# A change to a kernel

A Trainium2 kernel in raw Bass. Each change is traced through the code before it is run; then its result is given, and at the end why.

## The inputs

From the reference program:

~~~python
D_MODEL = 1024
BATCH = 1
SEQ = 128
DEPTH = 2
DEC_BATCH = 1
DEC_SEQ = 512
PAST_LEN = 128
GRID_W = 64
NORM_EPS = 1e-6
M_HEADS = 4
M_DH = 128
M_W = M_HEADS * M_DH
M_CHUNK = 64
G_HEADS = 4
G_DH = 128
G_W = G_HEADS * G_DH
G_CHUNK = 64
CONV_K = 5
A_HEADS = 8
A_KV = 2
A_DH = 64
A_GROUP = A_HEADS // A_KV
A_QW = A_HEADS * A_DH
A_KW = A_KV * A_DH
WINDOW = 128
A_BLOCK = 128
W_LEN = A_BLOCK + 2 * WINDOW
A_SCALE = A_DH ** -0.5
ROPE_BASE = 10000.0
P_HEADS = 8
P_NKEYS = 128
P_EXPERTS = P_NKEYS * P_NKEYS
P_DQ = 256
P_TOPK = 16
P_TOKBLOCK = 128
IN_SPLITS = (M_W, M_W, M_W, 2 * M_HEADS, 2 * M_HEADS, M_W,
             3 * G_W, 2 * G_HEADS, 2 * G_HEADS, G_W,
             A_QW, A_KW, A_KW, 3 * D_MODEL)
N_IN = sum(IN_SPLITS)
kernel_name = "hybrid_mlstm_gdn_swa_peer_diffusion_step"
F32 = jnp.float32
~~~

The reference program's inputs, by name, type and shape:

~~~text
x_prompt: float32 [1, 128, 1024]
x_sample: float32 [1, 512, 1024]
state_mlstm_C: float32 [1, 2, 2, 4, 128, 128]
state_mlstm_n: float32 [1, 2, 2, 4, 128]
state_mlstm_m: float32 [1, 2, 2, 4]
state_gdn_S: float32 [1, 2, 2, 4, 128, 128]
cache_attn_k: float32 [1, 2, 128, 2, 64]
cache_attn_v: float32 [1, 2, 128, 2, 64]
c: float32 [1, 1024]
c_ctx: float32 [1024]
ada_w: float32 [2, 1024, 6144]
ada_b: float32 [2, 6144]
norm1_g: float32 [2, 1024]
norm2_g: float32 [2, 1024]
w_in: float32 [2, 1024, 7968]
m_ig_b: float32 [2, 2, 4]
m_fg_b: float32 [2, 2, 4]
m_norm_g: float32 [2, 512]
g_conv_w: float32 [2, 5, 1536]
g_A_log: float32 [2, 2, 4]
g_dt_bias: float32 [2, 2, 4]
g_norm_g: float32 [2, 128]
a_qnorm_g: float32 [2, 64]
a_knorm_g: float32 [2, 64]
a_sink: float32 [2, 8]
w_br_m: float32 [2, 512, 1024]
w_br_g: float32 [2, 512, 1024]
w_br_a: float32 [2, 512, 1024]
w_out: float32 [2, 1024, 1024]
p_wq: float32 [2, 1024, 2048]
p_keys: float32 [2, 8, 2, 128, 128]
p_u: float32 [2, 16384, 1024]
p_v: float32 [2, 16384, 1024]
~~~

## The kernel

This version passes the check below. Parts that the changes do not touch are left out, as marked.

~~~python
import itertools
import math
import numpy as np
import concourse.bass as bass
from concourse import mybir
from contextlib import ExitStack, contextmanager
P = 128
DM = 1024
KD = DM // P
DEPTH = 2
NT = 5
TOK = NT * P
NH = 4
DH = 128
EPS = 1e-6
O_MQ, O_MK, O_MV, O_MI, O_MO = 0, 512, 1024, 1536, 1552
# ... lines 17 to 69 left out
    before = np.where(col >= row, 0.0, -BIG)
    after = np.where(col <= row, 0.0, -BIG)
# ... lines 72 to 76 left out
def program(nc, A, outs, scratch):
# ... lines 78 to 87 left out
    V, S, G = nc.vector, nc.scalar, nc.gpsimd
# ... lines 89 to 93 left out
    with top:
        def sb(scope, name, shape, dt=f32):
            return scope.enter_context(nc.sbuf_tensor(name, shape, dt))
        def sem(name):
            s = stage_scope[-1].enter_context(nc.semaphore(name))
            stage_sems.append(s)
            return s
# ... lines 101 to 114 left out
        pb = [top.enter_context(nc.psum_tensor(f"pb{i}", [P, 512], f32)) for i in range(8)]
        x = sb(top, "x", [P, NT, DM])
        ident = sb(top, "identity", [P, P])[:, :]
# ... lines 118 to 124 left out
        v4 = lambda a: a.rearrange("p (h s) -> p h s", h=4)
        def dram_cols(w, l, o, n):
            return w[l, :, o:o + n].rearrange("(k p) n -> p k n", p=P)
        chain_sem, chain_at = {}, {}
        def chain(name, eng):
            if name not in chain_sem:
                chain_sem[name], chain_at[name] = sem(f"{name}_chain"), 0
            def link(ins):
                chain_at[name] += 1
                ins.then_inc(chain_sem[name], 1)
                eng.wait_ge(chain_sem[name], chain_at[name])
            return link
        with stage():
            s_con = sem("constants_in")
            s_x = sem("x_in")
            s_cd = sem("cond_in")
            s_sil = sem("cond_done")
            s_lb = sem("base_cleared")
            with nc.Block() as block:
                @block.sync
                def _(sp):
                    sp.dma_start(ident[:, :], A["consts"][:, COFF["ident"][0]:COFF["ident"][0] + P]).then_inc(s_con, 16)
# ... lines 147 to 160 left out
        hT = hS = con = ones = lev = levT = sel = yT = alpha = betar = cols = decbc = None
        def layer(l):
            nonlocal hT, hS, con, ones, lev, levT, sel, yT, alpha, betar, cols, decbc
            with stage():
                stage_modulation(l)
            with ExitStack() as mix:
# ... lines 167 to 170 left out
                hS = [sb(mix, f"hS_{n}", [P, KD, TOK], f32r) for n in ("hi", "lo")]
# ... lines 172 to 174 left out
                cols = sb(mix, "cols", [P, NT, 4, 16])
                decbc = sb(mix, "decbc", [P, NT, 16])
                for b, build in enumerate((stage_mlstm, stage_deltanet, stage_attention)):
                    yT[b] = sb(mix, f"yT{b}", [P, 4, TOK])
                    with stage():
                        build(l)
# ... lines 181 to 188 stand in the diff
            return last
        def stage_modulation(l):
            ada_in = [sem(f"ada_in{k}") for k in range(KD)]
            ada_b_in, ada_done, mod_done, mod_out, s_sq, s_ms, s_rt, s_rs = [sem("ada_" + n) for n in (
                "bias_in", "product", "mod_done", "mod_out", "squared", "mean_square", "root", "rstd")]
            NCH = 4
            with ExitStack() as st:
                W = sb(st, "adaW", [P, KD, NCH * 512])
# ... lines 197 to 200 left out
                rows = lambda n: slice(32 * n, 32 * n + 2)
                with nc.Block() as block:
                    @block.sync
                    def _(sp):
                        for k in range(KD):
# ... lines 206 to 249 left out
        def norm_first(l, h, AB, proj_sems, chunks, Wb, Ws, ahead):
            s_in, s_mul, s_h, s_tr, s_evA, s_evV, con_in = [sem("nrm_" + n) for n in ("in", "mul", "h", "tr", "evA", "evV", "con_in")]
            w_in, w_hi, w_lo = proj_sems[0], proj_sems[1], proj_sems[2]
            with nc.Block() as block:
                @block.sync
                def _(sp):
# ... lines 256 to 259 left out
                    sp.dma_start(Wb[0][:, :, :], dram_cols(w, l, o, CW)).then_inc(w_in[0], 16)
# ... lines 261 to 263 left out
                    sp.dma_start(Wb[1][:, :, :], dram_cols(w, l, o, CW)).then_inc(w_in[1], 16)
                    sp.wait_ge(con_in, 16)
                @block.gpsimd
                def _(pool):
                    ahead["gpsimd"](pool)
                    pool.wait_ge(w_hi, 1)
                    G.tensor_tensor(Ws[0][1][:, :, :], Wb[0][:, :, :], Ws[0][0][:, :, :], ALU.subtract).then_inc(w_lo, 1)
                @block.scalar
                def _(act):
                    act.wait_ge(w_in[0], 16)
                    S.activation(Ws[0][0][:, :, :], Wb[0][:, :, :], ACT.Copy).then_inc(w_hi, 1)
                    for t in range(NT):
                        for j in range(2):
                            act.wait_ge(s_tr, 2 * t + j + 1)
                            S.activation(hS[0][:, 4 * j:4 * j + 4, t * P:(t + 1) * P], v4(pb[2 * (t % 2) + j][:, :]), ACT.Copy).then_inc(s_evA, 1)
                @block.vector
                def _(dve):
                    dve.wait_ge(s_in, 64)
                    for t in range(NT + 1):
# ... lines 283 to 288 left out
                        if t >= 1:
                            for j in range(2):
                                dve.wait_ge(s_evA, 2 * t - 1 + j)
                                part = (slice(None), slice(4 * j, 4 * j + 4), slice((t - 1) * P, t * P))
                                V.tensor_tensor(hS[1][part], v4(pb[2 * ((t - 1) % 2) + j][:, :]), hS[0][part], ALU.subtract).then_inc(s_evV, 1)
# ... lines 294 to 303 left out
        def gate_rows(l, scope, rowbuf):
            (r_w, r_wz, r_wc, r_clr, r_small, r_p1, r_p2, r_absz, r_exp, r_one, r_ln, r_ea, r_sg, r_mm, r_em, r_ai0, r_ai,
             r_wk0, r_wk, r_dsel, r_dec, r_tr, r_col, r_mout) = [sem("row_" + n) for n in (
# ... lines 307 to 310 left out
            w16s = [sb(scope, f"w16{n}", [P, 2, KD, 16], f32r) for n in ("hi", "lo")]
            w1, w2 = [[sb(scope, f"w{j}{n}", [P, KD, P], f32r) for n in ("hi", "lo")] for j in (1, 2)]
# ... lines 313 to 319 left out
            def sync(sp):
                for j, o in enumerate((O_MI, O_GA)):
                    sp.dma_start(w16[:, j, :, :], dram_cols(A["w_in"], l, o, 16)).then_inc(r_w, 16)
# ... lines 323 to 339 left out
            def gpsimd(pool):
                link = chain("pool", pool)
                G.memset(small[:, :], 0.0).then_inc(r_clr, 1)
                for w in (w1, w2):
                    for half in w:
                        G.memset(half[:, :, :].bitcast(f32), 0.0).then_inc(r_wz, 1)
# ... lines 346 to 349 left out
                for q in range(4):
                    d, isg = q // 2, q % 2
                    for j in range(2):
                        lo = w16s[j][:, isg, :, 4 * d:4 * d + 4]
                        hi = w16s[j][:, isg, :, 8 + 4 * d:12 + 4 * d]
                        soft, other = (lo, hi) if isg else (hi, lo)
                        G.tensor_copy(w1[j][:, :, 32 * q:32 * q + 4], soft).then_inc(r_wc, 1)
                        G.tensor_copy(w2[j][:, :, 32 * q:32 * q + 4], other).then_inc(r_wc, 1)
            def tensor_at(pe, i):
                if i == 0:
                    pe.wait_ge(r_wc, 16)
                    for j, (w, done) in enumerate(((w1, r_p1), (w2, r_p2))):
                        for k2, (o, n) in enumerate(HALVES):
                            product(pb[4 + 2 * j + k2][:, 0:n], lambda a, k: w[a][:, k, :], lambda a, k: hS[a][:, k, o:o + n], KD).then_inc(done, 1)
# ... lines 364 to 450 left out
                    V.tensor_copy(cols[:, t, :, :].rearrange("p j (q h) -> p j q h", q=4), src).then_inc(r_col, 1)
            return dict(sync=sync, gpsimd=gpsimd), dict(sync_after=sync_after, tensor_at=tensor_at, scalar=scalar, vector=vector)
        CW = 256
        def weight_buffers(scope, name, n_raw=3):
            return ([sb(scope, f"{name}_W{i}", [P, KD, CW]) for i in range(n_raw)],
# ... lines 456 to 465 stand in the diff
            def run(l, Wb, Ws):
                n_raw = len(Wb)
                with nc.Block() as block:
                    @block.sync
                    def _(sp):
                        if "sync" in beside:
                            beside["sync"](sp)
# ... lines 473 to 490 stand in the diff
                        if "tensor" in beside:
                            beside["tensor"](pe)
# ... lines 493 to 517 stand in the diff
                            if on_act[i]:
                                act.wait_ge(done, i + 1)
                                for out, a, b in pieces:
                                    src = pb[i % nb][:, a:b] if len(out.shape) == 2 else pb[i % nb][:, a:b].rearrange("p (h s) -> p h s", s=P)
                                    last = S.activation(out, src, ACT.Copy, scale=func) if isinstance(func, float) else S.activation(out, src, func)
                                last.then_inc(evA, 1)
                            if "scalar" in beside:
# ... lines 525 to 530 stand in the diff
                            if not on_act[i]:
                                dve.wait_ge(done, i + 1)
                                for out, a, b in pieces:
                                    src = pb[i % nb][:, a:b] if len(out.shape) == 2 else pb[i % nb][:, a:b].rearrange("p (h s) -> p h s", s=P)
                                    last = V.tensor_scalar(out, src, func, None, ALU.mult)
                                last.then_inc(evV, 1)
            return run
        FT, BT = (0, 1, 2, 3, 4), (0, 4, 3, 2, 1)
        def stage_mlstm(l):
            ada_in = [sem(f"ada_in{b}") for b in range(4)]
            ada_b_in, ada_done, ada_sum, ada_gain, ada_out = [sem("ada_" + n) for n in ("bias_in", "product", "bias_added", "gained", "out")]
            (m_st_in, m_zero, m_kt, m_ktev, m_D, m_KQ, m_dm, m_E, m_S, m_inter, m_is, m_intra, m_num, m_kw, m_upd, m_C, m_out, m_O) = [
                sem("m_" + n) for n in ("state_in", "zeroed", "k_transposed", "k_tokens", "D", "KQ", "masked", "E", "S", "inter",
                                        "inter_scaled", "intra", "num", "k_weighted", "update", "C", "state_out", "O")]
            with ExitStack() as st:
# ... lines 546 to 548 left out
                v1 = sb(st, "m_v1", [P, NT, 4, DH + 1])
                rowbuf = sb(st, "m_rows", [P, 7, TOK])
                mo = rowbuf[:, 0:4, :].rearrange("p j s -> p (j s)").rearrange("p (t e) -> p t e", t=NT)
                chunks = [(A["w_in"], o + CW * j) for o in (O_MQ, O_MK, O_MV, O_MO) for j in range(2)]
# ... lines 553 to 559 left out
                with ExitStack() as wst:
                    ahead, beside = gate_rows(l, wst, rowbuf)
                    Wb, Ws = weight_buffers(wst, "m", 2)
                    proj_sems = project_sems("mproj")
                    AB = rowbuf[:, :, :].rearrange("p j s -> p (j s)")[:, 0:4 * DM].rearrange("p (j g d) -> p j g d", j=2, g=2)
                    norm_first(l, h, AB, proj_sems, chunks, Wb, Ws, ahead)
                    project("mproj", chunks, jobs, beside, 4, proj_sems)(l, Wb, Ws)
                kt = sb(st, "m_k", [P, NT, 4, DH])
                O = sb(st, "m_O", [P, NT, 512])
                with ExitStack() as sc:
                    C = [[sb(sc, f"m_C{g}{d}", [P, 4, DH + 1]) for d in range(2)] for g in range(2)]
# ... lines 571 to 587 left out
                    with nc.Block() as block:
                        @block.sync
                        def _(sp):
# ... lines 591 to 597 left out
                            for d in range(2):
                                sp.dma_start(C[1][d][:, :, 0:DH], A["state_mlstm_C"][0, l, d, :, :, :].rearrange("h d e -> d h e")).then_inc(m_st_in, 16)
                                sp.dma_start(C[1][d][:, :, DH], A["state_mlstm_n"][0, l, d, :, :].rearrange("h d -> d h"),
                                             allow_slow_non_contiguous=True).then_inc(m_st_in, 16)
                            sp.wait_ge(m_C, 2)
                            for d in range(2):
                                sp.dma_start(new_C[0, l, d, :, :, :].rearrange("h d e -> d h e"), C[0][d][:, :, 0:DH]).then_inc(m_out, 16)
                                sp.dma_start(new_n[0, l, d, :, :].rearrange("h d -> d h"), C[0][d][:, :, DH],
                                             allow_slow_non_contiguous=True).then_inc(m_out, 16)
                            for g in range(1, 4):
                                load_modulation(g)
                            sp.wait_ge(ada_sum, 16)
                            sp.wait_ge(ada_gain, 4)
                            for j in range(4):
                                sp.dma_start(modd[:, 2 * DM:].rearrange("r (g j n) -> j r g n", g=4, j=4)[j], mod[quarter(j), :, :]).then_inc(ada_out, 16)
                            sp.wait_ge(m_out, 64)
# ... lines 614 to 627 stand in the diff
                                if u >= 2:
                                    pool.wait_ge(m_upd, u - 1)
                                G.tensor_tensor(kw[d][:, :, :], kt[:, c, :, :],
                                                cols[:, c, 1, 8 * d:8 * d + 4, None].to_broadcast([P, 4, DH]), ALU.mult).then_inc(m_kw, 1)
                        @block.tensor
                        def _(pe):
                            def modulation(g):
                                if g:
                                    pe.wait_ge(ada_sum, 4 * g)
                                for k in range(KD):
                                    if k % 2 == 0:
                                        pe.wait_ge(ada_in[k // 2], 16 * (g + 1))
                                    for j in range(4):
                                        last = mm(bM[quarter(j), 0:CW], condT[:, k, :], Wm[k // 2][:, k % 2, CW * j:CW * j + CW], start=(k == 0), stop=(k == KD - 1))
                                last.then_inc(ada_done, 1)
                            for t in range(NT):
                                if t >= 2:
                                    pe.wait_ge(m_ktev, t - 1)
                                for h in range(4):
                                    last = tr(pb[6 + t % 2][:, h * P:(h + 1) * P], kT[:, h, sl(t)], ident)
                                last.then_inc(m_kt, 1)
                            pe.wait_ge(m_zero, 1)
# ... lines 650 to 698 left out
                        def _(act):
                            for t in range(NT):
                                act.wait_ge(m_kt, t + 1)
                                S.activation(kt[:, t, :, :], v4(pb[6 + t % 2][:, :]), ACT.Copy).then_inc(m_ktev, 1)
# ... lines 703 to 716 left out
                        def _(dve):
                            link = chain("dve", dve)
                            for p in range(NT):
                                for d in range(2):
# ... lines 721 to 723 left out
                                    V.tensor_tensor(v4(E[d][:, :]), v4(bD[d][:, :]), mask[:, None, :].to_broadcast([P, 4, P]), ALU.min).then_inc(m_dm, 1)
# ... lines 725 to 745 left out
                                if p:
# ... lines 747 to 750 left out
                                    for j in range(4):
                                        V.tensor_tensor(mod[quarter(j), g, :], bM[quarter(j), 0:CW], mod[quarter(j), g, :], ALU.add).then_inc(ada_sum, 1)
# ... lines 753 to 767 left out
        def finish_mixer(which, l, O, gate, gain, width):
            s_in, s_gg, s_sq, s_ms, s_rt, s_y, s_tr, s_ev = [sem(f"fin_{n}") for n in (
# ... lines 770 to 825 left out
        def stage_attention(l):
# ... lines 827 to 831 left out
            with ExitStack() as st:
# ... lines 833 to 930 left out
                with ExitStack() as sc_:
# ... lines 932 to 935 left out
                    lo = (0, 1, 1, 2, 3)
                    hi = (0, 2, 3, 4, 4)
# ... lines 938 to 940 left out
                    with nc.Block() as block:
# ... lines 942 to 993 left out
                        def _(dve):
                            link = chain("dve", dve)
                            def mask(t):
# ... lines 997 to 1010 left out
                                V.tensor_tensor(mx[:, b, 1, :], sink[:, :], mx[:, b, 0, :], ALU.subtract).then_inc(a_df, 1)
                                dve.wait_ge(a_df, t + 1)
                                V.tensor_scalar(mx[:, b, 0, :], mx[:, b, 0, :], -1.0, None, ALU.mult).then_inc(a_nm, 1)
                            def o_evac(t):
                                dve.wait_ge(a_ot, t + 1)
                                V.tensor_copy(yT[2][:, :, t * P:(t + 1) * P], v4(pb[7][:, :])).then_inc(a_oe, 1)
# ... lines 1017 to 1031 left out
                        def _(act):
                            for t in range(NT):
# ... lines 1034 to 1040 left out
                                for h in range(AH):
                                    i = 8 * t + h
                                    act.wait_ge(a_pt, i + 1)
                                    if i >= 2:
                                        act.wait_ge(a_pv, i - 1)
                                    S.activation(pT[:, h % 2, 0:nk[t]], pb[4 + h % 2][:, 0:nk[t]], ACT.Copy).then_inc(a_pe, 1)
        NLEV = 7
        CH = 12
        TPAD = TOK + 6
# ... lines 1050 to 1058 stand in the diff
                "At_level", "X", "X_copied", "Y", "kvw", "W", "W_copied", "vn", "vn_copied", "inter", "inter_scaled", "intra", "O", "update",
                "S", "state_out")]
            with ExitStack() as st:
                O = sb(st, "g_O", [P, NT, 512])
                tokens = st.enter_context(ExitStack())
                qkv = sb(tokens, "g_qkv", [P, CH, TPAD])
# ... lines 1065 to 1070 left out
                with ExitStack() as cst:
# ... lines 1072 to 1076 left out
                    def clear_pads(pool):
                        for o, n in ((0, 2), (P + 2, 2), (TPAD - 2, 2)):
                            last = G.memset(qkv[:, :, o:o + n], 0.0)
# ... lines 1080 to 1116 left out
                with ExitStack() as cst:
# ... lines 1118 to 1122 left out
                    with nc.Block() as block:
                        @block.gpsimd
                        def _(pool):
# ... lines 1126 to 1129 left out
                            G.memset(coef[0:4, 0:1], float(DH)).then_inc(g_eps, 1)
                            G.memset(coef[0:4, 1:2], DH * EPS).then_inc(g_eps, 1)
                            G.memset(pick[:, 7:8], 1.0).then_inc(g_eps, 1)
                        @block.scalar
                        def _(act):
# ... lines 1135 to 1142 left out
                            for i in range(NT):
                                act.wait_ge(g_ktr, i + 1)
                                S.activation(vt[:, i, :], pb[6 + i % 2][:, :], ACT.Copy).then_inc(g_vte, 1)
                        @block.vector
                        def _(dve):
                            V.tensor_copy(spread[:, :, :], ident[0:8, 0:8, None].to_broadcast([8, 8, P])).then_inc(g_sp, 1)
# ... lines 1149 to 1158 left out
                        def _(pe):
# ... lines 1160 to 1164 left out
                            for i in range(2 * NT):
                                t, o = i % NT, (8, 4)[i // NT]
                                if i == NT:
                                    pe.wait_ge(g_sp, 1)
# ... lines 1169 to 1187 left out
                both = (0, 1)
                with ExitStack() as sc:
                    buf = lambda n: [sb(sc, f"g_{n}{d}", [P, 512]) for d in both]
                    EX, AM, AtW, Tv, Tt, QE, kb, vb, kd, it = [buf(n) for n in ("EX", "AM", "AtW", "Tv", "Tt", "QE", "kb", "vb", "kd", "it")]
                    St = [[sb(sc, f"g_S{g}{d}", [P, 512]) for d in both] for g in both]
                    bai = sb(sc, "g_bai", [P, NT, 16])
                    bk = [[pb[4 * d + i] for i in range(4)] for d in both]
                    bc = lambda a: a[:, None, :].to_broadcast([P, 4, P])
                    lvl = lambda d, j: bc((levT if d else lev)[:, j, :])
                    lvlT = lambda d, j: bc((lev if d else levT)[:, j, :])
                    with nc.Block() as block:
                        @block.sync
                        def _(sp):
                            for d in both:
                                sp.dma_start(v4(St[1][d][:, :]), A["state_gdn_S"][0, l, d, :, :, :].rearrange("h d e -> d h e")).then_inc(g_st_in, 16)
                            sp.wait_ge(g_S, 2)
                            for d in both:
                                sp.dma_start(new_S[0, l, d, :, :, :].rearrange("h d e -> d h e"), v4(St[0][d][:, :])).then_inc(g_out, 16)
                            sp.wait_ge(g_out, 32)
                        @block.gpsimd
                        def _(pool):
                            for d in both:
                                G.memset(St[0][d][:, :], 0.0)
                            G.memset(O[:, :, :], 0.0).then_inc(g_zero, 1)
                            G.tensor_tensor(bai[:, :, :], cols[:, :, 0, :], cols[:, :, 3, :], ALU.mult).then_inc(g_bai, 1)
                            pool.wait_ge(g_bai, 1)
                            for p in range(NT):
                                for d in both:
# ... lines 1216 to 1218 left out
                                    k3, v3 = v4(kt[:, c, :]), v4(vt[:, c, :])
                                    w = lambda a: a[:, :, None].to_broadcast([P, 4, DH])
                                    G.tensor_tensor(v4(kb[d][:, :]), k3, bai[:, c, r:r + 4, None].to_broadcast([P, 4, DH]), ALU.mult)
                                    G.tensor_tensor(v4(vb[d][:, :]), v3, cols[:, c, 3, r:r + 4, None].to_broadcast([P, 4, DH]), ALU.mult)
                                    G.tensor_tensor(v4(kd[d][:, :]), k3, cols[:, c, 1, r:r + 4, None].to_broadcast([P, 4, DH]), ALU.mult).then_inc(g_kb, 1)
                                for j in range(1, NLEV):
# ... lines 1225 to 1231 stand in the diff
                                        G.tensor_tensor(v4(AM[d][:, :]), v4(AtW[d][:, :]), lvlT(d, j), ALU.mult).then_inc(g_atm, 1)
                        @block.tensor
                        def _(pe):
                            pe.wait_ge(g_zero, 1)
                            for p in range(NT):
                                for d in both:
                                    u, c = 2 * p + d, tile(d, p)
                                    r = slice(64 * d + 32, 64 * d + 64)
# ... lines 1240 to 1253 left out
                                for d in both:
# ... lines 1255 to 1258 left out
                                    for h in range(4):
                                        last = tr(B[3][:, sl(h)], Tv[d][:, sl(h)], ident)
                                    last.then_inc(g_ket, 1)
                                for d in both:
                                    u, B = 2 * p + d, bk[d]
                                    pe.wait_ge(g_A, u + 1)
                                    for h in range(4):
                                        last = tr(B[0][:, sl(h)], AM[d][:, sl(h)], ident)
                                    last.then_inc(g_at, 1)
                                for j in range(1, NLEV):
                                    for d in both:
# ... lines 1270 to 1276 stand in the diff
                                    for d in both:
# ... lines 1278 to 1283 stand in the diff
                                            last = mm(B[3][:, sl(h)], EX[d][:, sl(h)], Tt[d][:, sl(h)], start=True, stop=True)
                                        last.then_inc(g_Y, 1)
                                for d in both:
                                    u, B = 2 * p + d, bk[d]
                                    pe.wait_ge(g_T, 14 * p + 2 * (NLEV - 1) + d + 1)
                                    pe.wait_ge(g_kb, u + 1)
# ... lines 1290 to 1294 left out
                                for d in both:
# ... lines 1296 to 1315 left out
                        def _(act):
                            for p in range(NT):
# ... lines 1318 to 1320 left out
                                for d in both:
                                    act.wait_ge(g_at, 2 * p + d + 1)
                                    S.activation(AtW[d][:, :], bk[d][0][:, :], ACT.Copy).then_inc(g_atc, 1)
                                for j in range(1, NLEV):
                                    for d in both:
                                        act.wait_ge(g_X, 12 * p + 2 * (j - 1) + d + 1)
                                        S.activation(EX[d][:, :], bk[d][1][:, :], ACT.Copy).then_inc(g_Xc, 1)
                                for d in both:
                                    u, c, B = 2 * p + d, tile(d, p), bk[d]
                                    act.wait_ge(g_W, u + 1)
                                    S.activation(AtW[d][:, :], B[1][:, :], ACT.Copy, scale=-1.0).then_inc(g_Wc, 1)
# ... lines 1332 to 1340 left out
                        def _(dve):
                            link = chain("dve", dve)
                            for p in range(NT):
                                for d in both:
                                    dve.wait_ge(g_D, 2 * p + d + 1)
                                    V.tensor_tensor(v4(EX[d][:, :]), v4(bk[d][0][:, :]), bc(K("maskB" if d else "maskF")), ALU.min).then_inc(g_dm, 1)
                                for d in both:
# ... lines 1348 to 1351 left out
                                    V.tensor_tensor(Tv[d][:, :], EX[d][:, :], B[1][:, :], ALU.mult).then_inc(g_QE, 1)
                                for d in both:
                                    u, c, B = 2 * p + d, tile(d, p), bk[d]
                                    dve.wait_ge(g_ket, u + 1)
                                    for h in range(4):
                                        last = V.scalar_tensor_tensor(out=AM[d][:, sl(h)], in0=B[3][:, sl(h)], scalar=cols[:, c, 3, 8 * d + 4 + h:8 * d + 5 + h],
                                                                      in1=K("strictF" if d else "strictB"), op0=ALU.mult, op1=ALU.mult)
                                    last.then_inc(g_A, 1)
# ... lines 1360 to 1367 stand in the diff
                                for j in range(1, NLEV):
                                    for d in both:
                                        B = bk[d]
                                        dve.wait_ge(g_Y, 12 * p + 2 * (j - 1) + d + 1)
                                        if j < NLEV - 1:
                                            V.tensor_tensor(Tv[d][:, :], Tv[d][:, :], B[2][:, :], ALU.subtract)
                                        V.tensor_tensor(Tt[d][:, :], Tt[d][:, :], B[3][:, :], ALU.subtract).then_inc(g_T, 1)
                                for d in both:
                                    u, B = 2 * p + d, bk[d]
                                    dve.wait_ge(g_vn, u + 1)
                                    V.tensor_copy(Tv[d][:, :], B[2][:, :]).then_inc(g_vnc, 1)
                                for d in both:
# ... lines 1380 to 1385 left out
                                    V.tensor_tensor(O[:, c, :], O[:, c, :], it[d][:, :], ALU.add).then_inc(g_O, 1)
# ... lines 1387 to 1400 left out
        def stage_merge(l):
            e_w, e_wb = [[sem(f"e_{n}{i}") for i in range(2)] for n in ("gate_w_in", "branch_w_in")]
            (e_hi, e_lo, e_gt, e_g, e_b, e_sg, e_pr, e_ad, e_tr, e_mhi, e_mlo, e_o, e_om, e_x) = [sem("e_" + n) for n in (
# ... lines 1404 to 1406 left out
            with ExitStack() as st:
                mg = sb(st, "mg", [P, NT, DM])
                Wg = [sb(st, f"e_Wg{i}", [P, KD, CW]) for i in range(2)]
                Ws = [[sb(st, f"e_W{part}{i}", [P, KD, CW], f32r) for part in ("hi", "lo")] for i in range(2)]
# ... lines 1411 to 1416 left out
                with nc.Block() as block:
                    @block.sync
                    def _(sp):
                        for n in range(NG3 + QB):
                            if n >= 2:
                                sp.wait_ge(e_lo, n - 1)
                            if n < NG3:
                                sp.dma_start(Wg[n % 2][:, :, :], dram_cols(A["w_in"], l, O_GATE + CW * n, CW)).then_inc(e_w[n % 2], 16)
# ... lines 1425 to 1427 left out
                            else:
                                sp.dma_start(Wg[n % 2][:, :, :], dram_cols(A["w_out"], l, CW * (n - NG3), CW)).then_inc(e_w[n % 2], 16)
# ... lines 1430 to 1435 left out
                    def _(pe):
                        for n in range(NG3):
                            pe.wait_ge(e_lo, n + 1)
                            pe.wait_ge(e_wb[n % 2], 16 * (n // 2 + 1))
                            for t in range(NT):
# ... lines 1441 to 1444 left out
                                product(pb[2 * (i % 2)][:, 0:CW], lambda a, k: hS[a][:, k, ts], lambda a, k: Ws[n % 2][a][:, k, :], KD).then_inc(e_g, 1)
# ... lines 1446 to 1459 left out
                        for q in range(QB):
                            n = NG3 + q
                            pe.wait_ge(e_lo, n + 1)
                            for t in range(NT):
# ... lines 1464 to 1468 left out
                                product(pb[i % 2][:, 0:CW], lambda a, k: hS[a][:, k, t * P:(t + 1) * P], lambda a, k: Ws[n % 2][a][:, k, :], KD).then_inc(e_o, 1)
                    @block.scalar
                    def _(act):
                        def weights_hi(n):
                            act.wait_ge(e_w[n % 2], 16 * (n // 2 + 1))
                            if n >= 2:
                                act.wait_ge(*products_of(n - 2))
                            S.activation(Ws[n % 2][0][:, :, :], Wg[n % 2][:, :, :], ACT.Copy).then_inc(e_hi, 1)
                        weights_hi(0)
                        for n in range(NG3):
                            weights_hi(n + 1)
                            for t in range(NT):
# ... lines 1481 to 1484 left out
                                S.activation(sg[:, i % 4, :], pb[2 * (i % 2)][:, 0:CW], ACT.Sigmoid).then_inc(e_sg, 1)
                        for t in range(NT):
                            for j in range(2):
                                act.wait_ge(e_tr, 2 * t + j + 1)
                                S.activation(hS[0][:, 4 * j:4 * j + 4, t * P:(t + 1) * P], v4(pb[4 + 2 * (t % 2) + j][:, :]), ACT.Copy).then_inc(e_mhi, 1)
# ... lines 1490 to 1492 left out
                    def _(dve):
                        def weights_lo(n):
                            dve.wait_ge(e_hi, n + 1)
                            V.tensor_tensor(Ws[n % 2][1][:, :, :], Wg[n % 2][:, :, :], Ws[n % 2][0][:, :, :], ALU.subtract).then_inc(e_lo, 1)
                        weights_lo(0)
                        for n in range(NG3):
                            weights_lo(n + 1)
                            for t in range(NT):
# ... lines 1501 to 1503 left out
                                V.tensor_tensor(sg[:, i % 4, :], sg[:, i % 4, :], pb[2 * (i % 2) + 1][:, 0:CW], ALU.mult).then_inc(e_pr, 1)
                        for t in range(NT):
                            for j in range(2):
                                dve.wait_ge(e_mhi, 2 * t + j + 1)
                                sl_ = (slice(None), slice(4 * j, 4 * j + 4), slice(t * P, (t + 1) * P))
                                V.tensor_tensor(hS[1][sl_], v4(pb[4 + 2 * (t % 2) + j][:, :]), hS[0][sl_], ALU.subtract).then_inc(e_mlo, 1)
                        dve.wait_ge(e_gt, 32)
                        for q in range(QB):
                            if q < QB - 1:
                                weights_lo(NG3 + q + 1)
                            for t in range(NT):
# ... lines 1515 to 1520 left out
                                V.tensor_tensor(sg[:, i % 4, :], pb[i % 2][:, 0:CW], gt[:, min(t, 1), cw(q)], ALU.mult).then_inc(e_om, 1)
# ... lines 1522 to 1894 left out
~~~

## The check

Each version is built for the chip and then run in the instruction-level simulator with its race detector on. The run must end, and the outputs must be finite and agree with the reference within bounds. A version can fail by a data race, a semaphore race, a deadlock, NaN or inf, wrong values, a read of memory that it has not written, or a refusal by the build. The simulator fills memory that was never written with NaN and refuses most reads of bytes that still belong to an earlier tile. The race detector takes semaphore waits and drains, with what follows from them, as order. Queue order serves between TensorE's matmuls and transposes, except in the row-tile case below; on another engine it does not order a compute instruction's write after an earlier compute instruction's read, whatever the distance. It also counts as data races, when nothing orders them, two engines on one PSUM bank and 32-partition quadrant, reads included; two matmuls from different row tiles of one tiling mode into one bank and quadrant; and two Pool instructions in which different Q7 cores both read or both write the same 16 partitions, the cores being counted from each operand's start partition. A wait on an engine's compute instruction covers its earlier compute instructions. Most reads of SBUF or PSUM bytes last written under another tensor's name are refused, padding included.

## Change 1, to the kernel above

~~~diff
--- before.py
+++ after.py
@@ -181,8 +181,10 @@
                 with stage():
                     stage_merge(l)
             stage_peer(l)
-        def product(out, lhs, rhs, n_k):
+        def product(out, lhs, rhs, n_k, ready=None):
             for k in range(n_k):
+                if ready:
+                    ready(k)
                 mm(out, lhs(0, k), rhs(0, k), start=(k == 0), stop=False)
                 mm(out, lhs(0, k), rhs(1, k), start=False, stop=False)
                 last = mm(out, lhs(1, k), rhs(0, k), start=False, stop=(k == n_k - 1))
@@ -456,10 +458,12 @@
                     [[sb(scope, f"{name}_W{part}{i}", [P, KD, CW], f32r) for part in ("hi", "lo")] for i in range(2)])
         HALVES = ((0, 320), (320, 320))
         def project_sems(name):
-            return [sem(f"{name}_w_in{i}") for i in range(3)], *[sem(f"{name}_{n}") for n in ("w_hi", "w_lo", "product", "evac_act", "evac_dve")]
+            return [sem(f"{name}_w_in{i}") for i in range(3)], *[sem(f"{name}_{n}") for n in (
+                "w_hi", "w_lo", "product", "evac_act", "evac_dve", "first_in", "first_hi", "first_lo")]
         def project(name, chunks, jobs, beside=None, nb=8, begun=None):
             beside = beside or {}
-            in_, hi, lo, done, evA, evV = begun or project_sems(name)
+            in_, hi, lo, done, evA, evV, first_in, first_hi, first_lo = begun or project_sems(name)
+            base = 0 if begun else 1
             on_act = ["vector" in beside or j[5] in (ACT.Sigmoid, ACT.Silu) or i % 2 == 0 for i, j in enumerate(jobs)]
             act_before = [sum(on_act[:i]) for i in range(len(jobs) + 1)]
             last_job = {j[0]: i for i, j in enumerate(jobs)}
@@ -473,18 +477,25 @@
                         for n, (w, o) in enumerate(chunks):
                             if begun and n < 2:
                                 continue
-                            if n >= n_raw:
-                                sp.wait_ge(lo, n - n_raw + 1)
-                            sp.dma_start(Wb[n % n_raw][:, :, :], dram_cols(w, l, o, CW)).then_inc(in_[n % n_raw], 16)
+                            if n == n_raw and base:
+                                sp.wait_ge(first_lo, 2)
+                            elif n >= n_raw:
+                                sp.wait_ge(lo, n - n_raw + 1 - base)
+                            if n == 0:
+                                for j in range(2):
+                                    ks = slice(4 * j, 4 * j + 4)
+                                    sp.dma_start(Wb[0][:, ks, :], w[l, 512 * j:512 * j + 512, o:o + CW].rearrange("(k p) n -> p k n", p=P)).then_inc(first_in, 16)
+                            else:
+                                sp.dma_start(Wb[n % n_raw][:, :, :], dram_cols(w, l, o, CW)).then_inc(in_[n % n_raw], 16)
                         if "sync_after" in beside:
                             beside["sync_after"](sp)
                     @block.gpsimd
                     def _(pool):
                         if "gpsimd" in beside:
                             beside["gpsimd"](pool)
-                        for n in range(1 if begun else 0, len(chunks)):
+                        for n in range(1, len(chunks)):
                             W, (Wh, Wl) = Wb[n % n_raw], Ws[n % 2]
-                            pool.wait_ge(hi, n + 1)
+                            pool.wait_ge(hi, n + 1 - base)
                             G.tensor_tensor(Wl[:, :, :], W[:, :, :], Wh[:, :, :], ALU.subtract).then_inc(lo, 1)
                     @block.tensor
                     def _(pe):
@@ -493,25 +504,30 @@
                         for i, (n, kind, c, tokens, pieces, func) in enumerate(jobs):
                             if "tensor_at" in beside:
                                 beside["tensor_at"](pe, i)
-                            pe.wait_ge(lo, n + 1)
+                            if n or begun:
+                                pe.wait_ge(lo, n + 1 - base)
                             if i >= nb:
                                 pe.wait_ge(evA if on_act[i - nb] else evV,
                                            act_before[i - nb + 1] if on_act[i - nb] else i - nb + 1 - act_before[i - nb + 1])
+                            ready = (lambda k: pe.wait_ge(first_lo, k // 4 + 1) if k % 4 == 0 else None) if i == 0 and base else None
                             if kind == "rows":
-                                last = product(pb[i % nb][:, 0:CW], lambda a, k: hS[a][:, k, c * P:(c + 1) * P], lambda a, k: Ws[n % 2][a][:, k, :], KD)
+                                last = product(pb[i % nb][:, 0:CW], lambda a, k: hS[a][:, k, c * P:(c + 1) * P], lambda a, k: Ws[n % 2][a][:, k, :], KD, ready)
                             else:
                                 o, w = tokens
-                                last = product(pb[i % nb][:, 0:w], lambda a, k: Ws[n % 2][a][:, k, c * P:(c + 1) * P], lambda a, k: hS[a][:, k, o:o + w], KD)
+                                last = product(pb[i % nb][:, 0:w], lambda a, k: Ws[n % 2][a][:, k, c * P:(c + 1) * P], lambda a, k: hS[a][:, k, o:o + w], KD, ready)
                             last.then_inc(done, 1)
                     @block.scalar
                     def _(act):
                         def weights_hi(n):
-                            act.wait_ge(in_[n % n_raw], 16 * (n // n_raw + 1))
+                            act.wait_ge(in_[n % n_raw], 16 * (n // n_raw + 1 - (base if n % n_raw == 0 else 0)))
                             if n >= 2:
                                 act.wait_ge(done, last_job[n - 2] + 1)
                             S.activation(Ws[n % 2][0][:, :, :], Wb[n % n_raw][:, :, :], ACT.Copy).then_inc(hi, 1)
                         if not begun:
-                            weights_hi(0)
+                            for j in range(2):
+                                act.wait_ge(first_in, 32 if j else 16)
+                                ks = slice(4 * j, 4 * j + 4)
+                                S.activation(Ws[0][0][:, ks, :], Wb[0][:, ks, :], ACT.Copy).then_inc(first_hi, 1)
                         for i, (n, kind, c, tokens, pieces, func) in enumerate(jobs):
                             if n + 1 < len(chunks) and (i == 0 or jobs[i - 1][0] != n):
                                 weights_hi(n + 1)
@@ -525,6 +541,11 @@
                                 beside["scalar"](act, i)
                     @block.vector
                     def _(dve):
+                        if not begun:
+                            for j in range(2):
+                                dve.wait_ge(first_hi, j + 1)
+                                ks = slice(4 * j, 4 * j + 4)
+                                V.tensor_tensor(Ws[0][1][:, ks, :], Wb[0][:, ks, :], Ws[0][0][:, ks, :], ALU.subtract).then_inc(first_lo, 1)
                         if "vector" in beside:
                             beside["vector"](dve, evA)
                         for i, (n, kind, c, tokens, pieces, func) in enumerate(jobs):
@@ -614,14 +635,14 @@
                             sp.wait_ge(ada_out, 64)
                         @block.gpsimd
                         def _(pool):
+                            for d in range(2):
+                                G.memset(C[0][d][:, :, :], 0.0)
+                            G.memset(v1[:, :, :, DH:DH + 1], 1.0)
+                            G.memset(O[:, :, :], 0.0).then_inc(m_zero, 1)
                             for j in range(4):
                                 pool.dma_start(mod[quarter(j), :, :], A["ada_b"][l, None, 2 * DM:].rearrange("o (g j n) -> j o g n", g=4, j=4)[j].to_broadcast(
                                     [2, 4, CW])).then_inc(ada_b_in, 16)
                                 pool.dma_start(gain2[quarter(j), :], A["norm2_g"][l, None, CW * j:CW * j + CW].to_broadcast([2, CW])).then_inc(ada_b_in, 16)
-                            for d in range(2):
-                                G.memset(C[0][d][:, :, :], 0.0)
-                            G.memset(v1[:, :, :, DH:DH + 1], 1.0)
-                            G.memset(O[:, :, :], 0.0).then_inc(m_zero, 1)
                             for u, (p, d) in enumerate(units):
                                 c = tile(d, p)
                                 pool.wait_ge(m_ktev, NT)
@@ -1050,9 +1071,9 @@
         TCONV = TOK + 2
         def stage_deltanet(l):
             (g_cw, g_cwt, g_cwe, g_pad, g_eps, g_cv, g_si, g_sq, g_ss, g_sr, g_ri, g_rb, g_nr, g_ktr, g_kte, g_vte,
-             g_bai, g_sp) = [sem("g_" + n) for n in (
+             g_bai, g_sp, g_Ar, g_Tv0) = [sem("g_" + n) for n in (
                 "conv_w_in", "conv_w_transposed", "conv_w_evac", "pads_zeroed", "eps_set", "conv", "silu", "squared", "square_sum", "root",
-                "inverse_norm", "inverse_norm_spread", "normed", "kv_transposed", "k_evac", "v_evac", "beta_decay", "spread_set")]
+                "inverse_norm", "inverse_norm_spread", "normed", "kv_transposed", "k_evac", "v_evac", "beta_decay", "spread_set", "A_read", "Tv_begun")]
             (g_st_in, g_zero, g_D, g_KK, g_dm, g_E, g_QE, g_ket, g_A, g_at, g_atc, g_T, g_atm, g_X, g_Xc, g_Y, g_kb, g_W, g_Wc, g_vn, g_vnc,
              g_in, g_inc, g_it, g_O, g_up, g_S, g_out) = [sem("g_" + n) for n in (
                 "state_in", "zeroed", "D", "KK_QK", "masked", "E", "E_products", "KE_transposed", "A", "A_transposed", "At_copied", "T",
@@ -1225,7 +1246,7 @@
                                     for d in both:
                                         u = 2 * p + d
                                         if j == 1:
-                                            pool.wait_ge(g_T, 14 * p + d + 1)
+                                            pool.wait_ge(g_Ar, u + 1)
                                             pool.wait_ge(g_atc, u + 1)
                                         else:
                                             pool.wait_ge(g_X, 12 * p + 2 * (j - 2) + d + 1)
@@ -1270,7 +1291,10 @@
                                         B = bk[d]
                                         n = 12 * p + 2 * (j - 1) + d
                                         pe.wait_ge(g_atm, n + 1)
-                                        pe.wait_ge(g_T, 14 * p + 2 * (j - 1) + d + 1)
+                                        if j == 1:
+                                            pe.wait_ge(g_Tv0, 2 * p + d + 1)
+                                        else:
+                                            pe.wait_ge(g_T, 14 * p + 2 * (j - 1) + d + 1)
                                         for h in range(4):
                                             last = mm(B[1][:, sl(h)], AM[d][:, sl(h)], Tv[d][:, sl(h)], start=True, stop=True)
                                         last.then_inc(g_X, 1)
@@ -1278,6 +1302,8 @@
                                         B = bk[d]
                                         n = 12 * p + 2 * (j - 1) + d
                                         pe.wait_ge(g_Xc, n + 1)
+                                        if j == 1:
+                                            pe.wait_ge(g_T, 14 * p + d + 1)
                                         for h in range(4):
                                             if j < NLEV - 1:
                                                 mm(B[2][:, sl(h)], Tt[d][:, sl(h)], EX[d][:, sl(h)], start=True, stop=True)
@@ -1360,8 +1386,13 @@
                                 for d in both:
                                     u = 2 * p + d
                                     dve.wait_ge(g_A, u + 1)
-                                    link(V.tensor_tensor(v4(Tv[d][:, :]), v4(AM[d][:, :]), lvl(d, 0), ALU.mult))
-                                    link(V.tensor_tensor(v4(Tv[d][:, :]), bc(ident), v4(Tv[d][:, :]), ALU.subtract))
+                                    V.tensor_tensor(v4(Tv[d][:, :]), v4(AM[d][:, :]), lvl(d, 0), ALU.mult).then_inc(g_Ar, 1)
+                                for d in both:
+                                    u = 2 * p + d
+                                    dve.wait_ge(g_Ar, u + 1)
+                                    V.tensor_tensor(v4(Tv[d][:, :]), bc(ident), v4(Tv[d][:, :]), ALU.subtract).then_inc(g_Tv0, 1)
+                                for d in both:
+                                    u = 2 * p + d
                                     dve.wait_ge(g_atc, u + 1)
                                     link(V.tensor_tensor(v4(Tt[d][:, :]), v4(AtW[d][:, :]), lvlT(d, 0), ALU.mult))
                                     V.tensor_tensor(v4(Tt[d][:, :]), bc(ident), v4(Tt[d][:, :]), ALU.subtract).then_inc(g_T, 1)
~~~

### Trace

1. The diff, hunk by hunk.
 - `product` takes an optional `ready`, called before the three matmuls of each k.
 - `project_sems` adds `first_in`, `first_hi`, `first_lo`; `project` unpacks them and sets `base` (0 if `begun`, else 1).
 - Sync: chunk 0 becomes two DMAs into `Wb[0]`, k 0-3 and k 4-7, both on `first_in`; waits on `lo` shift by `base`.
 - Pool: the low-part loop starts at n = 1 and waits `hi >= n + 1 - base`.
 - Tensor: job 0 waits on `first_lo` through `ready`; other waits shift.
 - Scalar: two half copies into `Ws[0][0]` on `first_hi`; the `in_` counts shift.
 - Vector: two half subtractions into `Ws[0][1]` on `first_lo`.
 - mLSTM Pool: memsets move in front of the `mod`/`gain2` DMAs.
 - DeltaNet: new `g_Ar`, `g_Tv0`; the waits of Pool and PE at j = 1 change, and the Tv and Tt starts on Vector are split.

2. Unpacking. `project_sems` returns a list of three plus eight semaphores, 9 items: `w_hi, w_lo, product, evac_act, evac_dve, first_in, first_hi, first_lo` after the list. Nine names take them. `norm_first` reads only items 0, 1 and 2, unchanged. For `begun`, base = 0, and the Pool loop from 1 is what it was; chunk 0's `lo` comes from `norm_first`. The n = 0 DMA branch is skipped by `continue`. The counts agree.

3. Counts with base = 1, n_raw = 3.
 - Scalar: `weights_hi(1)` waits `in_[1] >= 16` and raises `hi` to 1. Pool at n = 1 waits `hi >= 1` and raises `lo` to 1. PE for n = 1 waits `lo >= 1`.
 - Sync at n = 3 waits `first_lo >= 2`, so Vector has read both halves of `Wb[0]`, and Scalar has too, through `first_hi`. At n = 4 it waits `lo >= 1`, the reader of `Wb[1]`.
 - n = 3 is the first DMA on `in_[0]`: Scalar waits 16*(1+1-1) = 16. n = 6 gives 32. n = 4 on `in_[1]` gives 32, as it should.
 - PE job 0: k = 0 waits `first_lo >= 1`, k = 4 waits 2. k 5-7 are covered by that. Jobs later in chunk 0 follow on the PE queue.
 No off-by-one and no cycle: sync, Scalar, Vector and PE form a straight chain for chunk 0.

4. Legality and first writers. The half DMA reads `w[l, 512j:512j+512, o:o+CW]` rearranged to [128, 4, 256], matching `Wb[0][:, ks, :]`; row 512j + 128k + p goes to k slot 4j + k, as in `dram_cols`. The Vector subtraction has two SBUF inputs with start partition 0 and an f32r output, the form already used in `stage_merge`. All 8 slots of both parts are written before PE reads them.

5. Do the two half DMAs keep the half waits sound? The lines are `sp.dma_start(Wb[0][:, ks, :], ...).then_inc(first_in, 16)` for j = 0 and j = 1, with no `sp.wait_ge` between. The consumer is `act.wait_ge(first_in, 32 if j else 16)`, followed by a copy of `Wb[0][:, ks, :]`. For j = 0 the wait is 16 while both DMAs can be in flight, and the semaphore can total 32. The Trainium skill, on DMA semaphores, says each DMA's engines finish independently, that completion is not FIFO per issuing engine, and that two DMAs in flight sharing a semaphore let an intermediate wait pass before the first has landed. With 16 increments from j = 0 and 16 from j = 1, the value 16 can be made of, for instance, 12 of the first and 4 of the second. The wait at 16 can thus be met by the increments of either DMA, and the half it guards may be absent.

6. Is anything else ordering them? Issuing both from SP gives no completion order. The wait of 32 for j = 1 is sound, since it takes every increment, but it comes after the first copy. The other in-flight loads on printed lines use `in_[n % n_raw]`, one per slot, or wait for the whole total, such as `dve.wait_ge(s_in, 64)`. The new wait has neither protection. It is reached in every `project` call without `begun`; the callers for the other mixers are in omitted lines, but the first-half machinery and the default `begun=None` exist for them, and only the mLSTM call prints `proj_sems`.

7. mLSTM Pool move. The memsets touch `C[0]`, `v1`, `O`; the DMAs touch `mod` and `gain2`. The buffers are disjoint. `m_zero` rises earlier and `ada_b_in` later; the memsets wait for nothing, so no cycle arises.

8. DeltaNet Pool. At j = 1 Pool overwrites `AM[d]`. Readers: the Vector product, now signalled by `g_Ar` (p = 0: 1, 2; p = 4: 9, 10), and the PE transpose, covered by `g_atc` through `g_at`. The wait `g_Ar >= u + 1` matches u = 2p + d. Vector's later `AtW` read meets only a Pool read of `AtW`. Closed.

9. DeltaNet Vector and PE. The second Tv instruction waits `g_Ar >= u + 1`, so its read and overwrite follow the first. PE's X product waits `g_Tv0 >= 2p + d + 1`, the finished Tv, and overwrites B[1], whose Vector reader (the `g_QE` product) lies earlier on Vector and is covered by that wait. Scalar's EX write waits on `g_X`, also behind the Vector reads of EX. PE's Y waits `g_T >= 14p + d + 1` before reading Tt; 2 + 12 increments per p keep the 14. Vector's rewrite of Tv at j = 1 waits for `g_Y`, behind X. The Tt start uses SBUF only, so it meets no PSUM bank under X. Closed.

10. Weighing. Counts, shapes and the DeltaNet reordering hold. The fault that stands is the intermediate wait on `first_in`, shared by two DMAs with nothing between them. It also leaves the first half's read unordered with its DMA write, but the wait met by different increments comes first and is present on any schedule. The forecast is a semaphore race report at the first `project` call without `begun`.

Verdict before the run: it fails with a semaphore race (chance of passing: 7 in 100).

### Result

The version failed with a semaphore race.

~~~text
SemaphoreRace: Activation (I-3792) waits for semaphore $103 gproj_first_in >= 16, which can be met by SP (I-3109) (incremented it to 16) and also by SP (I-3114) (incremented it to 32): on hardware the wait may pass after either.
~~~

## Trying a fix

Step 5 found this fault: I-3109 and I-3114 are the two half DMAs, both counted on `gproj_first_in`, and Activation's I-3792 is the wait for 16. Each half can have its own semaphore; `in_[0]`, idle until n = n_raw, can count the second without another semaphore.

~~~diff
--- before.py
+++ after.py
@@ -485,5 +485,5 @@
                                 for j in range(2):
                                     ks = slice(4 * j, 4 * j + 4)
-                                    sp.dma_start(Wb[0][:, ks, :], w[l, 512 * j:512 * j + 512, o:o + CW].rearrange("(k p) n -> p k n", p=P)).then_inc(first_in, 16)
+                                    sp.dma_start(Wb[0][:, ks, :], w[l, 512 * j:512 * j + 512, o:o + CW].rearrange("(k p) n -> p k n", p=P)).then_inc(in_[0] if j else first_in, 16)
                             else:
                                 sp.dma_start(Wb[n % n_raw][:, :, :], dram_cols(w, l, o, CW)).then_inc(in_[n % n_raw], 16)
@@ -520,5 +520,5 @@
                     def _(act):
                         def weights_hi(n):
-                            act.wait_ge(in_[n % n_raw], 16 * (n // n_raw + 1 - (base if n % n_raw == 0 else 0)))
+                            act.wait_ge(in_[n % n_raw], 16 * (n // n_raw + 1))
                             if n >= 2:
                                 act.wait_ge(done, last_job[n - 2] + 1)
@@ -526,5 +526,5 @@
                         if not begun:
                             for j in range(2):
-                                act.wait_ge(first_in, 32 if j else 16)
+                                act.wait_ge(in_[0] if j else first_in, 16)
                                 ks = slice(4 * j, 4 * j + 4)
                                 S.activation(Ws[0][0][:, ks, :], Wb[0][:, ks, :], ACT.Copy).then_inc(first_hi, 1)
~~~

`first_in` now receives 16 in all, from half 0. `in_[0]` receives 16 from half 1, 32 with n = n_raw and 48 with n = 2 * n_raw, matching the restored formula. The n = n_raw DMA waits for `first_lo >= 2`, which follows Scalar's wait for 16 through `first_hi`, so it cannot meet that wait early. The `begun` counts are unchanged and no semaphore is added. The remaining risk is a hidden fault in the DeltaNet reordering or in left-out lines. Chance of passing: 88 in 100.

The patched version passed the check.

The run confirms that one semaphore per half clears the race report; the patched version was not run on a chip. It cures the fault: each wait for 16 now has one DMA behind it, and the n = n_raw load raises `in_[0]` only after Scalar's wait on it. The split, the half copies and the overlap stay. No other printed place needs mending. No run tested the mLSTM or DeltaNet hunks alone.

## Why change 1 failed

The rule is from the Trainium skill's DMA page: two DMAs in flight must not share a semaphore behind an intermediate wait. Before the change chunk 0 was one DMA on `in_[0]`, awaited whole. On a chip the result could be wrong: in a test program on trn2 a wait on a shared semaphore was observed to pass over stale partitions, so Scalar could copy old bytes of k 0 to 3. The harm in this kernel was not run on a chip.

The trace in hindsight. The forecast before the first run was right, and step 5 decided it.

Step 6 is false in "The other in-flight loads on printed lines use `in_[n % n_raw]`, one per slot, or wait for the whole total". The printed loads of `stage_merge` use `e_w[n % 2]`, which is also one semaphore per slot but is not in that list. The finding does not depend on it.

The caller without `begun` in step 6 rested on left-out lines; the name `gproj_first_in` settles that one exists. The disjoint buffers of step 7 rest on partly unprinted allocations. The patched version keeps the shifted `lo` and `hi` counts, the mLSTM move and the DeltaNet waits, and takes back the shift of the `in_` count in `weights_hi`. The check accepts them together. No second fault showed.

To carry over. When one load is split into several DMAs so that work can start on the first part, check that every wait for a part has its own semaphore for that part, or that the later DMAs on the shared semaphore are issued only after that wait or after the earlier part has completed. Issuing all the DMAs from one queue is not enough.
